# A change to a kernel

A Trainium2 kernel in raw Bass. Each change is traced through the code before it is run; then its result is given, and at the end why.

## The inputs

From the reference program:

~~~python
D_MODEL = 1024
BATCH = 1
SEQ = 256
DEPTH = 1
HEAD_DIM = 64
N_HEADS_A = D_MODEL // (2 * HEAD_DIM)
N_HEADS_B = D_MODEL // (2 * HEAD_DIM)
WIDTH_A = N_HEADS_A * HEAD_DIM
WIDTH_B = N_HEADS_B * HEAD_DIM
MIX_WIDTH = WIDTH_A + WIDTH_B
N_IDX_HEADS = 8
IDX_DIM = 64
TOPK_MAX = 256
D_FF = 2816
N_BUCKETS = 32
MAX_DISTANCE = 128
SPARSE_BLOCK = 32
SB_BLOCK = 128
N_SUBLAYERS = 3
N_MOD = 3 * N_SUBLAYERS
EPS = 1e-6
IN_SIZES = [WIDTH_A, WIDTH_A, WIDTH_A, N_IDX_HEADS * IDX_DIM, IDX_DIM, N_IDX_HEADS,
            WIDTH_B, WIDTH_B, WIDTH_B]
IN_COLS = sum(IN_SIZES)
IN_SPLITS = list(np.cumsum(IN_SIZES)[:-1])
DEPTH_2 = 2
N_A = DEPTH_2 // 2
N_B = DEPTH_2 - N_A
DIFF_HEADS = 8
DIFF_HEAD_DIM = 64
DIFF_V_DIM = 2 * DIFF_HEAD_DIM
DIFF_QK_WIDTH = DIFF_HEADS * 2 * DIFF_HEAD_DIM
DIFF_V_WIDTH = DIFF_HEADS * DIFF_V_DIM
MLA_HEADS = 8
MLA_NOPE = 128
MLA_ROPE = 64
MLA_V = 128
Q_LORA = 384
KV_LORA = 256
D_FF_2 = 4 * D_MODEL
ROPE_THETA = 10000.0
SUBLN_EPS = 1e-5
def setup_inputs(seed=0):
    out = dict(first_inputs(seed))
    for name, value in second_inputs(seed + 1).items():
        if name != "x":
            out[name + "_2"] = value
    return out
def setup_inputs(seed=0):
    import zlib
    import numpy as np
    out = dict(_drawn_inputs(seed))
    spreads = {}
    factors = {'g_out_b': 3.159,
     'attn_norm_g_2': 3.169,
     'lambda_q2_2': 8.0,
     'lambda_k2_2': 6.884,
     'subln_g_2': 4.569,
     'kv_in_norm_g_2': 8.0,
     'kv_norm_g_2': 8.0,
     'q_norm_g_2': 8.0,
     'mlp_norm_g_2': 2.743,
     'final_norm_g_2': 7.879,
     'lambda_q1_2': 6.194,
     'lambda_k1_2': 3.055}
    for name, (base, spread) in spreads.items():
        noise = np.random.default_rng([zlib.crc32(name.encode()), seed]).standard_normal(out[name].shape)
        drawn = base * np.exp(spread * noise) if base else spread * noise
        out[name] = __import__('jax').numpy.asarray(drawn.astype(out[name].dtype))
    for name, factor in factors.items():
        out[name] = (out[name] * factor).astype(out[name].dtype)
    return out
~~~

## The kernel

This version passes the check below. Parts that the changes do not touch are left out, as marked.

~~~python
from contextlib import ExitStack
import numpy as np
import concourse.bass as bass
from concourse import mybir
P = 128
D = 1024
T = 256
UW = 1024
CW = 2 * UW
NR = 5
NS = 5
NEG = -float(2 ** 100)
MASKED, TAKEN, BETWEEN = -1.0e38, -3.0e38, -2.0e38
EPS = 1e-6
DFF = 2816
# ... lines 16 to 39 left out
NEARLY = 256
LAST = 3
# ... lines 42 to 50 left out
def stream_plan():
    def spread(units, mods, wide=1.15):
        out, rest = [], [("ada", m) for m in mods for _ in range(8)]
# ... lines 54 to 60 left out
    def ffn(name, blocks, ups, made=0, ahead=0):
        units = []
# ... lines 63 to 68 left out
    rest = ffn("ffn0_", DFF // P, ("gate", "up"), 8)
# ... lines 70 to 86 left out
class Lane:
    def __init__(self, engine, sem):
        self.engine, self.sem = engine, sem
        self.count, self.seen = 0, {}
    def wait(self, *after):
        for a in after:
            for sem, value in ([a] if isinstance(a, tuple) else a or []):
                if self.seen.get(id(sem), 0) < value:
                    self.seen[id(sem)] = value
                    self.engine.wait_ge(sem, value)
    def do(self, op, *after):
        self.wait(*after)
        self.count += 1
        op(self.engine).then_inc(self.sem, 1)
        return self.sem, self.count
    def quiet(self, op, *after):
        self.wait(*after)
        op(self.engine)
    def load(self, out, in_, sem, value, *after):
        self.wait(*after)
        self.engine.dma_start(out, in_).then_inc(sem, 16)
        return sem, value
    def last(self):
# ... lines 110 to 112 left out
        self.ap, self.free = ap, []
# ... lines 114 to 119 left out
        room.free = list(after)
# ... lines 121 to 130 left out
class Side:
    def __init__(self, width, gap=2, cost=0):
        self.width, self.gap, self.cost, self.now = width, gap, cost, 0
        self.waiting, self.active = [], []
    def add(self, part, when=lambda: True):
        self.waiting.append((part, when))
# ... lines 137 to 144 left out
    def begin(self):
        for n, (part, when) in enumerate(self.waiting):
# ... lines 147 to 151 left out
    def nudge(self, time=1):
        self.now += time
        for _ in range(2):
            if self.active and self.active[0][0] <= self.now:
                self.advance(self.active.pop(0)[1])
            elif len(self.active) >= self.width or not self.begin():
                return
    def step(self, begin=True):
# ... lines 160 to 162 left out
        at, part = self.active.pop(0)
        self.now = max(self.now, at)
        self.advance(part)
def build(nc, stream, x, c_row, cols, const, g_post, rel, lam, final_g, out):
    plan = stream_plan()
    with ExitStack() as ctx:
# ... lines 169 to 176 left out
        tmp = sb("tmp", [P, 2, D])
# ... lines 178 to 194 left out
        dg = sb("dg", [P, 2, P])
# ... lines 196 to 203 left out
        pacc = ctx.enter_context(nc.psum_tensor("pacc", [P, 4, 512], F32))
        scratch = nc.dram_tensor("bias_rows", [8, 384], F32).ap()
        pe = Lane(nc.tensor, sem("s_pe"))
        act = Lane(nc.scalar, sem("s_act"))
        dve = Lane(nc.vector, sem("s_dve"))
# ... lines 209 to 212 left out
        fix = [Room(pacc[:, b, :]) for b in range(4)]
        def open_fix(first=False):
            banks.items[:] = fix + banks.items if first else banks.items + fix
        def close_fix():
            for b in fix:
# ... lines 218 to 228 left out
        ident, ones = const_of("ident"), const_of("ones")
        pos = {"chunk": 0, "unit": 0, "used": 0, "split": 0}
        freed, ready, raw_free = {}, {}, {}
        hold = []
# ... lines 233 to 240 left out
        s_cr, s_c, s_x, s_x1, s_k, s_late, s_rel = (sem("s_" + n) for n in ("cr", "c", "x", "x1", "k", "late", "rel"))
        crow = arena[0:1, 6144:7168]
        t_c = act.load(crow, c_row, s_cr, 16)
        t_const = act.load(cst[:, 0:NEARLY], const[:, 0:NEARLY], s_k, 16)
# ... lines 245 to 249 left out
        def ada_unit(m, src, arrived):
            k = ada["n"][m]
            ada["n"][m] += 1
            t = dve.do(lambda e: e.scalar_tensor_tensor(src, src, 1.0, silu_c[:, :], ALU.mult, ALU.mult,
# ... lines 254 to 256 left out
        def feed(until=None, limit=100):
            while not hold and limit and pos["unit"] < (until or len(plan)):
                limit -= 1
                n, w = pos["unit"], pos["split"]
                kind = plan[n][0]
                c = n // 2
                arrived = (s_raw[c % NR], 16 * (c // NR + 1))
                src = raw[:, c % NR, (n % 2) * UW:(n % 2 + 1) * UW]
                if kind == "ada":
                    raw_free[n] = ada_unit(plan[n][1], src, arrived)
                elif kind == "pad":
                    raw_free[n] = []
                else:
                    if w >= NS and w - NS not in freed:
                        return
                    s, room = w % NS, freed.get(w - NS, [])
                    t_hi = act.do(lambda e: e.activation(whi[:, s, :], src, ACT.Copy), arrived, room)
                    t_lo = dve.do(lambda e: e.tensor_tensor(wlo[:, s, :], src, whi[:, s, :].bitcast(F32),
                                                            ALU.subtract), arrived, room, t_hi)
                    ready[w] = raw_free[n] = [t_hi, t_lo]
                    pos["split"] += 1
# ... lines 278 to 283 stand in the diff
                n = pos["used"]
                assert weights[n] == name, (weights[n], name)
                pos["used"] += 1
                self.n, self.ready, s = n, ready[n], n % NS
                self.hi, self.lo = whi[:, s, :], wlo[:, s, :]
            def part(self, a, b):
                return self.hi[:, a:b], self.lo[:, a:b]
            def release(self, tok):
                freed[self.n] = [tok]
        def products(outs, after, signal=True, between=None):
            tok = None
            for n, (o, pairs, start, stop) in enumerate(outs):
                for k, (lt, rh, late) in enumerate(pairs):
                    pe.wait(after, late)
                    for j, (a, b) in enumerate(((0, 0), (0, 1), (1, 0))):
                        first, last = k == 0 and j == 0, k == len(pairs) - 1 and j == 2
                        def op(e):
                            return e.matmul(o, lt[a], rh[b], start=start and first, stop=stop and last)
                        if last and n == len(outs) - 1 and signal:
                            tok = pe.do(op)
                        else:
                            pe.quiet(op)
                    if between is not None and k % 4 == 3 and k < len(pairs) - 1:
                        between()
            return tok
        def put(o, lt, rh, start=False, stop=False, *after):
            pe.quiet(lambda e: e.matmul(o, lt, rh, start=start, stop=stop), *after)
        def put_last(o, lt, rh, start=False, *after):
            return pe.do(lambda e: e.matmul(o, lt, rh, start=start, stop=True), *after)
        def busy(n):
            b = banks.take()
            for k in range(n):
                tk = put_last(b.ap[:, 0:P], identr[:, :], identr[:, :], True, b.free)
            banks.give(b, tk)
        class Parts:
            def __init__(self, hi, lo, at={}):
                self.hi, self.lo, self.t, self.at, self.half = hi, lo, {}, at, {}
            def rows(self, k):
                if k in self.at:
                    return self.at[k]
                return self.hi[:, k, :], self.lo[:, k, :]
            def tokens(self, k, i):
                return tuple(a[:, i * P:(i + 1) * P] for a in self.rows(k))
        def block_T(o, unit, tiles, parts, after, between=None):
            pairs = [(unit.part(t * P, (t + 1) * P), parts.rows(k), parts.t[k]) for k, t in enumerate(tiles)]
            return products([(o, pairs, True, True)], [*unit.ready, *after], True, between)
        def last_units(names, meeting, cross, between=None):
            units, meets, done = [], [], [[None, None], [None, None]]
            order = [(n, 0, f) for n in range(LAST) for f in range(2)] + [(n, 1, f) for f in range(2) for n in range(LAST)]
            if not cross.halves:
                order = [(0, 0, 0), (0, 0, 1), (1, 0, 0), (1, 0, 1), (0, 1, 0), (2, 0, 0), (2, 0, 1), (1, 1, 0), (2, 1, 0),
                         (0, 1, 1), (1, 1, 1), (2, 1, 1)]
            for n, i, f in order:
                if n == len(units):
                    if n and between is not None:
                        between()
                    units.append(Unit(names[n]))
                    meets.append(meeting(n))
                meet, late = meets[n]
                done[i][f] = products([(fix[2 * i + f].ap, [(meet[i], units[n].part(f * 512, f * 512 + 512), late)],
                                        False, n == LAST - 1)], units[n].ready)
                if (i, f) == (1, 1):
                    units[n].release(done[1][1])
                if n == LAST - 1 and not cross.halves:
                    cross.part(i, f, done[i][f])
# ... lines 349 to 351 left out
        def rows_times(names, chunks, parts, beside=None, cross=None, between=None, lead=None):
            def pair(k):
                while k not in parts.t:
                    side.step()
                return [parts.tokens(k, i) for i in range(2)], parts.t[k]
            done, start = [[None, None], [None, None]], 0
            def unit_half(n, u, i, meet, late):
                after = list(u.ready)
                if n == 0:
                    after += fix[2 * i].free + fix[2 * i + 1].free
# ... lines 362 to 375 stand in the diff
                        elif n == 1:
                            lead()
                if beside:
                    beside()
            for n in range(start, len(names)):
                if cross is not None and n == len(names) - LAST:
                    hold.append(n)
                    return last_units(names[n:], lambda m: pair(chunks[n + m]), cross, between)
                meet, late = pair(chunks[n])
                u = Unit(names[n])
                for i in range(2):
                    unit_half(n, u, i, meet[i], late)
                    if between is not None:
                        between()
                u.release(done[1][1])
                if beside:
                    beside()
                feed()
            return done
# ... lines 395 to 397 left out
        def square_rows(i):
            t_sq.append(act.do(lambda e: e.activation(tmp[:, i, :], h[:, i, :], ACT.Square, accum_out=ssq[:, i:i + 1]),
# ... lines 400 to 413 left out
        t_idr = act.do(lambda e: e.activation(identr[:, :], ident, ACT.Copy), t_const)
        pe.wait(t_const, t_idr)
        half = mod[:, 39:40]
        t_half = pool.do(lambda e: e.memset(half, -0.5))
# ... lines 418 to 422 left out
        def power(r, v, t):
            w = v.shape[-1]
            ex = half if w == 1 else half.to_broadcast([P, w])
            return pool.do(lambda e: e.tensor_tensor(r, v, ex, ALU.pow), t, t_zero)
        def rstd(ssq, n, eps, *after):
            w = ssq.shape[-1]
            v, r = new_stat(w), new_stat(w)
            if isinstance(eps, float):
                t = dve.do(lambda e: e.tensor_scalar(v, ssq, 1.0 / n, eps, ALU.mult, ALU.add), *after)
            else:
                t = dve.do(lambda e: e.scalar_tensor_tensor(v, ssq, 1.0 / n, eps, ALU.mult, ALU.add), *after)
            return r, power(r, v, t)
        def normed(src, dst, n, eps, *after):
            ssq = new_stat()
            t = act.do(lambda e: e.activation(dst, src, ACT.Square, accum_out=ssq), *after)
            r, t = rstd(ssq, n, eps, t)
            return dve.do(lambda e: e.tensor_scalar(dst, src, r, None, ALU.mult), t)
        dg_free = {0: [], 1: []}
        def diagonal(i, r, *after):
            return dve.do(lambda e: e.tensor_scalar(dg[:, i, :], ident, r, None, ALU.mult), *after, dg_free[i])
        def turn(src, chunks, after, by=None):
# ... lines 444 to 456 left out
        def part_scaled(held, outs, *after):
            last = {}
# ... lines 459 to 465 left out
        def chunk_parts(parts, k, b, tk, s=None, *after, give=True):
# ... lines 467 to 529 left out
        class Crossing:
            halves = True
# ... lines 532 to 575 left out
            def norms(self, root=True):
                for i in range(2):
# ... lines 578 to 580 left out
                    t = dve.do(lambda e: e.scalar_tensor_tensor(v, self.p[i][:, 0:1], EPS, self.p[i][:, 1:2], ALU.add,
                                                                ALU.add), t)
# ... lines 583 to 586 left out
            def scale(self, i):
                r, t = self.r[i]
                self.rows[i] = []
                for f in range(2):
                    w = slice(f * 512, f * 512 + 512)
                    t = dve.do(lambda e: e.tensor_scalar(tmp[:, i, w], h[:, i, w], r, None, ALU.mult), t, self.new[i, f])
                    self.rows[i].append(t)
            def turn(self, i):
                rows = h if self.free else tmp
                self.held[i] = []
                for g in range(4):
                    b = banks.take()
                    for c in range(2):
                        k = 2 * g + c
                        tk = pe.do(lambda e: e.transpose(b.ap[:, c * P:(c + 1) * P], rows[:, i, k * P:(k + 1) * P], ident),
                                   self.rows[i][k // 4], b.free)
                    self.held[i].append((b, tk))
            def scaled(self, i, *pairs):
                w = slice(i * P, i * P + P)
                for g in pairs:
                    b, tk = self.held[i][g]
                    for n, (parts, scale, shift, after) in enumerate(self.outs):
                        for c in range(2):
                            k, o, z = 2 * g + c, b.ap[:, c * P:(c + 1) * P], self.zs(n)
                            if shift is None:
                                t = act.do(lambda e: e.activation(z[:, k, w], o, ACT.Copy, scale=scale(k)), tk, after())
                            else:
                                t = act.do(lambda e: e.activation(z[:, k, w], o, ACT.Identity, bias=shift(k),
                                                                  scale=scale(k)), tk, after())
# ... lines 616 to 620 left out
            def split(self, i, *pairs):
                for g in pairs:
                    for n, (parts, scale, shift, after) in enumerate(self.outs):
                        z = self.zs(n)[:, 2 * g:2 * g + 2, i * P:i * P + P]
                        hi, lo = (a[:, 2 * g:2 * g + 2, i * P:i * P + P] for a in (parts.hi, parts.lo))
                        t1 = dve.do(lambda e: e.tensor_copy(hi, z), self.z[n, i, g])
                        t2 = dve.do(lambda e: e.tensor_tensor(lo, z, hi.bitcast(F32), ALU.subtract), t1)
                        for k in (2 * g, 2 * g + 1):
                            parts.half[k, i] = [t1, t2]
                            if i:
                                parts.t[k] = parts.half[k, 0] + parts.half[k, 1]
# ... lines 632 to 640 left out
            def second(self, done):
                self.done[1] = done
                if self.free:
                    self.begin(1, 0)
                    self.begin(1, 1)
                    self.mean(1)
                    busy(10)
                    self.turn(0)
                    self.scaled(0, 0, 1, 2, 3)
                    self.split(0, 0, 1)
# ... lines 651 to 657 stand in the diff
                self.begin(1, 0)
                self.begin(1, 1)
                self.mean(1)
                busy(16)
                self.turn(0)
                self.scaled(0, 0, 1)
                self.split(0, 0)
                self.update(1, 0)
                self.update(1, 1)
                self.scaled(0, 2, 3)
                self.split(0, 1)
# ... lines 669 to 681 stand in the diff
        class Whole(Crossing):
            halves = False
            def part(self, i, f, tok):
                self.done.setdefault(i, {})[f] = tok
                self.update(i, f)
            def second(self, done):
                pass
            def finish(self, first=False, limit=100):
                four = [banks.take() for _ in range(4)]
                held = fix[0:2] + four + fix[2:4] if first else four + fix
                tok = {}
                for i, c in ([(0, c) for c in range(7)] + [(1, c) for c in range(4)] + [(0, 7)] +
                             [(1, c) for c in range(4, 8)]):
                    tok[c, i] = pe.do(lambda e: e.transpose(held[c].ap[:, i * P:(i + 1) * P], h[:, i, c * P:(c + 1) * P],
                                                            ident), self.rows[i][c // 4], held[c].free)
                part_scaled([(b, tok[c, 1]) for c, b in enumerate(held)],
                            [(parts, scale) for parts, scale, _, _ in self.outs])
                hold.clear()
                close_fix()
                feed(None, limit)
        class Ending(Crossing):
            def final(self, i, f):
                w = slice(f * 512, f * 512 + 512)
                self.gated[i, f] = dve.do(lambda e: e.tensor_tensor(tmp[:, i, w], h[:, i, w], fg[:, w], ALU.mult),
# ... lines 706 to 713 left out
            def write(self, i):
                r, t = self.r[i]
                a, b = tmp[:, i, 0:512], tmp[:, i, 512:1024]
                t0 = act.do(lambda e: e.activation(a, a, ACT.Copy, scale=r), t, self.gated[i, 0])
                t1 = dve.do(lambda e: e.tensor_scalar(b, b, r, None, ALU.mult), t, self.gated[i, 1])
# ... lines 719 to 731 left out
        def hidden_steps(j, gate, up, held, tk):
# ... lines 733 to 739 left out
            t = dve.do(lambda e: e.tensor_tensor(hm[:, m, :], sg[:, m, :], up, ALU.mult), t, hid[m])
            for b in held:
                if b in fix:
# ... lines 743 to 746 left out
            t1 = act.do(lambda e: e.activation(hi, hm[:, m, :], ACT.Copy), t, free)
# ... lines 748 to 754 left out
        def first_two(names, parts, lag):
            held, units = [banks.take(), banks.take()], [Unit(n) for n in names]
# ... lines 757 to 767 left out
        def rows_first(name, parts, lead):
            rows = arena[:, 10752:11776].rearrange("p (i w) -> p i w", i=2)
            done, ts = rows_times([(name + "r", k) for k in range(8)], range(8), parts, lead=lead), []
            for i in range(2):
                gate, up = fix[2 * i], fix[2 * i + 1]
                t = act.do(lambda e: e.activation(rows[:, i, :], gate.ap, ACT.Silu), done[i])
                t = dve.do(lambda e: e.tensor_tensor(rows[:, i, :], rows[:, i, :], up.ap, ALU.mult), t, done[i])
                gate.free, up.free = [t], [t]
                ts.append(t)
            def turned():
                now = {}
                for n, (hi, lo) in enumerate(((hhi, hlo), (mhi, mlo))):
                    b = banks.take()
                    for i in range(2):
                        for c in range(2):
                            j = 2 * n + c
                            tk = pe.do(lambda e: e.transpose(b.ap[:, c * T + i * P:c * T + i * P + P],
                                                             rows[:, i, j * P:(j + 1) * P], ident), ts[i], b.free)
                    z = b.ap.rearrange("p (c t) -> p c t", c=2)
                    free = hid["free"].pop(2 * n) + hid["free"].pop(2 * n + 1)
                    t1 = act.do(lambda e: e.activation(hi[:, 0:2, :], z, ACT.Copy), tk, free)
# ... lines 789 to 794 left out
        def feed_forward(name, blocks, gated, parts, cross, extra=None, made=(), ahead=None, turned=None):
            now = dict(enumerate(made))
            hid["ring"] = 8 if gated else 5
            steps = ffn_steps(blocks, len(made), 1 if gated else 2) if turned is None else ffn_steps(blocks, 4, 1, 2)
            for what, j in steps[:-LAST]:
                if what == "pair" and j == 5 and turned is not None:
                    now.update(turned())
                if what == "down":
# ... lines 803 to 805 left out
                    for i in range(2):
                        outs = [(fix[2 * i + f].ap, [(hidden_tokens(ps, i), u.part(f * 512, f * 512 + 512), pt)],
                                 j == 0, False) for f in range(2)]
                        after = list(u.ready)
                        if j == 0:
                            after += fix[2 * i].free + fix[2 * i + 1].free
                        done.append([products([o], after) for o in outs])
                    u.release(done[1][1])
                    hid["free"][ps] = [done[1][1]]
                    feed()
                elif j == 0:
                    (b0, b1), (t0, t1) = first_two([(name + "gate", 0), (name + "up", 0)] if gated else
                                                   [(name + "up", 0), (name + "up", 1)], parts, 0 if gated else 5)
# ... lines 819 to 823 left out
                    feed()
                elif j not in now:
                    b = banks.take()
                    for n, w in enumerate(("gate", "up") if gated else ("up",)):
                        u = Unit((name + w, j))
                        tk = block_T(b.ap[:, n * T:(n + 1) * T], u, range(8), parts, b.free)
# ... lines 830 to 832 left out
                    feed()
                    if j == blocks - 1:
                        hold.append(j)
# ... lines 836 to 839 left out
            last = range(blocks - LAST, blocks)
            last_units([(name + "down", n) for n in last],
                       lambda m: ([hidden_tokens(now[last[m]][0], i) for i in range(2)], now[last[m]][1]), cross)
            for n in last:
                hid["free"][now[n][0]] = [pe.last()]
        n1 = Parts(nhi, nlo)
        sc = [mod[:, 0:8], mod[:, 16:24]]
# ... lines 847 to 863 stand in the diff
            t_shift = dve.do(lambda e: e.tensor_tensor(sh[0][:, 0:1], adac[:, 0:1], b_shift[:, 0:1], ALU.add),
                             ada["done"][0, 0], t_cols)
            t_scale = dve.do(lambda e: e.scalar_tensor_tensor(sc[0][:, 0:1], adac[:, 8:9], g_pre[:, 0:1], gain[:, 0:1],
                                                              ALU.mult, ALU.add), ada["done"][1, 0], t_gain)
            return t_shift, t_scale
        def columns(k):
            t_shift = act.do(lambda e: e.activation(sh[0][:, k:k + 1], adac[:, k:k + 1], ACT.Identity,
                                                    bias=col("b_ada", k)), ada["done"][0, k], t_cols)
            t_scale = act.do(lambda e: e.activation(sc[0][:, k:k + 1], adac[:, 8 + k:9 + k], ACT.Identity,
                                                    bias=gain[:, k:k + 1], scale=col("g_pre", k)),
                             ada["done"][1, k], t_gain)
            return t_shift, t_scale
        def rest_of_rows():
            for c in range(1, 8):
                o, tk = zs[c]
                z = wk[:, 0:6, :].rearrange("p a b -> p (a b)")[:, c * T:(c + 1) * T]
                t = act.do(lambda e: e.activation(z, o, ACT.Copy), tk)
                fix[c // 2].free = [t]
                zs[c] = (z, t)
        by_column = [[(j, n) for n in range(2) for j in range(8)]] * 7 + [[(j, n) for j in range(8) for n in range(2)]]
# ... lines 884 to 889 stand in the diff
                feed(3)
# ... lines 891 to 901 stand in the diff
            for four in range(4):
                some = order[4 * four:4 * four + 4]
                passes = [(p, jn) for jn in some for p in ((0, 0), (1, 0), (0, 1))]
                if k == 0:
                    passes = [(p, jn) for p in ((0, 0), (0, 1), (1, 0)) for jn in some]
                left = {jn: 3 for jn in some}
                for (a, c), (j, n) in passes:
                    b, u = held[j], units[n]
                    w, o = u.part(j * P, (j + 1) * P), b.ap[:, n * T:(n + 1) * T]
                    pe.wait([u.ready[a]], [n1.t[k][c]], b.free if k == 0 else [])
                    left[j, n] -= 1
                    first, last = k == 0 and n == 0 and left[j, n] == 2, k == 7 and n == 1 and left[j, n] == 0
                    def op(e):
                        return e.matmul(o, w[a], x[c], start=first, stop=last)
                    done = left[j, n] == 0 and j == [a for a, m in order if m == n][-1]
                    if done or last:
# ... lines 918 to 920 left out
                        if last:
# ... lines 922 to 928 left out
        hold.clear()
        gate_turned[:] = [t_scale]
        feed()
# ... lines 932 to 944 left out
        def modulations(now=False):
            if todo and (todo[0][0], 7) in ada["done"]:
                seen.append(0)
                if now or len(seen) > 2:
                    seen.clear()
                    todo.pop(0)[1]()
                    if not now:
                        feed()
        s_sc, s_tab = sem("s_sc"), sem("s_tab")
        staged, table = arena[:, 6144:8192], arena[:, 10496:12544]
        def constants_and_table():
# ... lines 956 to 961 left out
            for lane in (pe, dve, pool):
                lane.wait(t_late)
            for c in range(3):
                s = float(c != 1)
                t_cau = act.do(lambda e: e.activation(causalr[:, c, :], const_of("causal"), ACT.Copy, scale=s), t_late)
                t_str = act.do(lambda e: e.activation(strictr[:, c, :], const_of("strict"), ACT.Copy, scale=s), t_late)
            yield
            yield
            pe.wait(t_cau, t_str)
            b = banks.take()
            tk = put_last(b.ap[0:8, 0:384], wk[0:32, 7, 0:8], const_of("bucket", 32), True, t_rel, b.free)
            t = act.do(lambda e: e.activation(wk[0:8, 6, :], b.ap[0:8, 0:384], ACT.Copy), tk)
# ... lines 974 to 994 left out
        cross = Crossing([(n1, lambda c: sc[1][:, c:c + 1], lambda c: sh[1][:, c:c + 1],
                           lambda: [got["sh1"], got["sc1"]])], 0, lambda: got["g0"], with_ln)
# ... lines 997 to 1002 left out
        side = Side(5)
# ... lines 1004 to 1007 left out
        def halved(o, b, s, after, turn=0):
# ... lines 1009 to 1150 left out
        done = rows_times([("in_v", k) for k in range(8)], range(8), n1, modulations, lead=cross.lead)
# ... lines 1152 to 1164 left out
        for i in range(2):
            b = banks.take()
            pairs = [(n1.tokens(k, i), u.part(k * 72, k * 72 + 72), []) for k in range(8)]
# ... lines 1168 to 1184 left out
        rest = [2]
        def ripe(*js):
            return all(j in t_q and side.now - born[j] >= rest[0] for j in js)
# ... lines 1188 to 1210 left out
        def half_out(a, chunk, t_in, junk):
            ts = half_norms(a, t_in, junk)
# ... lines 1213 to 1216 left out
        for hh in range(8):
# ... lines 1218 to 1220 left out
        for hh in range(8):
# ... lines 1222 to 1253 left out
        cross = Crossing([(n1, lambda c: sc[0][:, c:c + 1], lambda c: sh[0][:, c:c + 1],
                           lambda: [got["sh2"], got["sc2"]])], 1, lambda: got["g1"], with_silu)
# ... lines 1256 to 1265 left out
        cross = Crossing([(n1, lambda c: col("attn_g", c), None, list)], 0, lambda: got["g2"], with_ln)
        feed_forward("ffn1_", DFF // P, True, n1, cross, modulations, (), other_gates, turned)
        early.close()
        n2 = Parts(sb("n2hi", [P, 8, T], F32R), sb("n2lo", [P, 8, T], F32R))
# ... lines 1270 to 1291 left out
        def roped(o, b, tk, s, cos=cos, sin=sin, t_tables=None):
# ... lines 1293 to 1303 left out
            else:
                t = [dve.do(lambda e: e.tensor_tensor(o[q, c, :], xb.ap[q, :], yb.ap[q, :], ALU.add), t, t0)
                     for c, q in enumerate(lohi)]
# ... lines 1307 to 1318 left out
        done = rows_times([("v", k) for k in range(8)], range(8), n1, during_v, lead=cross.lead)
        l4, lp = lrow.rearrange("p (a d) -> p a d", a=4), arena[:, 10496:10624].rearrange("p (a d) -> p a d", a=2)
        t = dve.do(lambda e: e.tensor_tensor(lp, l4[:, 0:4:2, :], l4[:, 1:4:2, :], ALU.mult), t_l)
        ls, le, nl = new_stat(2), new_stat(2), new_stat(1)
        t = dve.do(lambda e: e.tensor_reduce(ls, lp, AX_X, ALU.add), t)
# ... lines 1324 to 1327 left out
        for i in range(2):
            for f in range(2):
                t = copied_by(vd[:, i, f * 512:f * 512 + 512], fix[2 * i + f].ap, f, cross.r[i], done[i])
                fix[2 * i + f].free = [t]
# ... lines 1332 to 1335 left out
        def diff_head(hh):
            parts, held = [], [banks.take(), banks.take()]
            for b in held:
                masked(b, causalr)
            for c, b in enumerate(held):
                put(b.ap[:, 0:P], qT[:, 2 * hh + c, 0:P], kT[:, hh, 0:P], False, False, t_q[hh], t_q[8 + hh])
                tk = put_last(b.ap[:, P:3 * P], qT[:, 2 * hh + c, P:T], kT[:, hh, :])
                ex = rooms.take()
                sm, t_e = softmax_exp(b.ap, ex, tk)
                banks.give(b, *t_e)
                parts.append((ex, sm, t_e))
            (x0, s0, t0), (x1, s1, t1) = parts
            r0, r1 = new_stat(2), new_stat(2)
            t0 = dve.do(lambda e: e.reciprocal(r0, s0), t0)
            t1 = dve.do(lambda e: e.reciprocal(r1, s1), t1)
            t1 = dve.do(lambda e: e.tensor_scalar(r1, r1, nl, None, ALU.mult), t1, t_nl)
            ts = []
            for i in range(2):
                a, w = widths(i)
                t = dve.do(lambda e: e.tensor_scalar(x0.ap[:, a:a + w], x0.ap[:, a:a + w], r0[:, i:i + 1], None,
                                                     ALU.mult), t0)
                ts.append(dve.do(lambda e: e.scalar_tensor_tensor(x0.ap[:, a:a + w], x1.ap[:, a:a + w], r1[:, i:i + 1],
                                                                  x0.ap[:, a:a + w], ALU.mult, ALU.add), t, t1))
            rooms.give(x1, *ts)
            yield 4
            pt, t = transpose_p(x0, ts)
            yield
            b, tk = times_v(pt, [vd[:, i, P * hh:P * hh + P] for i in range(2)], P, t, t_v)
            ov, ds, ssq = rooms.take(), rooms.take(), new_stat(2)
            for i in range(2):
                to = (ov, ds)[i]
                t = act.do(lambda e: e.activation(to.ap[:, 2 * P:3 * P], b.ap[:, i * P:i * P + P], ACT.Square,
                                                  accum_out=ssq[:, i:i + 1]), tk, to.free)
            r, t = rstd(ssq, P, 1e-5, t)
            for i in range(2):
                t_ov = dve.do(lambda e: e.tensor_scalar(ov.ap[:, i * P:i * P + P], b.ap[:, i * P:i * P + P], r[:, i:i + 1],
                                                        None, ALU.mult), t, ov.free)
            banks.give(b, t_ov)
            rooms.give(ds, t)
            yield 4
            b = banks.take()
            for i in range(2):
                tk = pe.do(lambda e: e.transpose(b.ap[:, i * P:i * P + P], ov.ap[:, i * P:i * P + P], ident), t_ov, b.free)
            rooms.give(ov, tk)
# ... lines 1380 to 1387 stand in the diff
        for hh in range(8):
            for g in (0, 8):
                if hh == 7:
                    banks.retire(fix[2:4] if g else fix[0:2])
                b = banks.take()
                u = Unit(("qk", g + hh))
                tk = block_T(b.ap[:, 0:T], u, range(8), n1, b.free, side.nudge)
                u.release(tk)
                rope = roped(kT[:, hh, :] if g else qT[:, 2 * hh:2 * hh + 2, :], b, tk, 1.0 if g else 0.125, *by_r)
                next(rope)
                feed()
                side.nudge()
                side.soon(rope_end(g + hh, rope))
# ... lines 1401 to 1407 stand in the diff
            def extra():
                steps.append(0)
                if len(steps) == 8:
                    cross.norms(False)
            return extra
        cross, was = Whole([(n1, lambda c: col("kv_in_g", c), None, list),
                            (n2, lambda c: col("attn_g", 8 + c), None, list)], factor=cross), cross
# ... lines 1415 to 1417 left out
        t_diag = diagonals_of(cross)
        eps_of = []
        for i in range(2):
            e_, (v, t) = new_stat(), cross.v[i]
# ... lines 1422 to 1443 stand in the diff
            if (name, f) == ("dq", 3):
                ckv, cq = Parts(hhi, hlo), Parts(mhi, mlo)
                part_scaled(turn(tmp[:, :, 0:T], 2, t_ckv), [(ckv, lambda c: col("kv_g", c))])
            feed()
# ... lines 1448 to 1456 stand in the diff
        u.release(tk)
        qn, kn, vm, qr = view(6144, 8, T), view(2048, 8, T), view(4096, 2, D), padded[:, 0:8, :]
# ... lines 1459 to 1465 stand in the diff
            for g in range(2):
                b = banks.take()
                for c in range(2):
                    k = 4 * g + 2 * c
                    tk = block_T(b.ap[:, c * T:(c + 1) * T], u, (k, k + 1), ckv, b.free)
                n = 4 * f + 2 * g
                if n == 0:
                    t_kr = next(rope)
                t = copied(kn[:, n:n + 2, :], b.ap.rearrange("p (c t) -> p c t", c=2), g, tk)
# ... lines 1475 to 1480 stand in the diff
        t_v = []
        for i in range(2):
            for f in range(2):
                t = copied(vm[:, i, f * 512:f * 512 + 512], fix[2 * i + f].ap, f, done[i])
                fix[2 * i + f].free = [t]
                t_v.append(t)
        open_fix()
        scale = 192.0 ** -0.5
        t_qn, t_qr, t_a = {}, {}, []
        t_q = t_qr
        def latent_head(hh):
            b = banks.take()
            masked(b, causalr)
            for i in range(2):
                a, w = widths(i)
                put(b.ap[:, a:a + w], qn[:, hh, P * i:P * i + P], kn[:, hh, 0:w], False, False, t_qn[hh], t_kn[hh])
            put(b.ap[:, 0:P], qr[:, hh, 0:P], kr[:, 0:P], False, False, t_qr[hh // 2], t_kr)
# ... lines 1498 to 1503 left out
            for i in range(2):
                a, w = widths(i)
                t = dve.do(lambda e: e.tensor_scalar(ex.ap[:, a:a + w], ex.ap[:, a:a + w], rs[:, i:i + 1], None,
                                                     ALU.mult), t)
# ... lines 1508 to 1511 left out
            v = [vm[:, i, P * hh:P * hh + P] for i in range(2)]
            put(b.ap[:, 0:T], v[0], pt.ap[:, 0:T], True, False, t, t_v, b.free)
            tk = put_last(b.ap[:, P:T], v[1], pt.ap[:, T:3 * P])
            rooms.give(pt, tk)
# ... lines 1516 to 1522 stand in the diff
        units, pend = [], None
        for n, blk in enumerate(UQ_ORDER):
            if n == len(UQ_ORDER) - 3:
                banks.retire(fix)
            b = banks.take()
            for k in range(3):
                m = 3 * n + k
                if m % 8 == 0:
                    units.append(Unit(("uq", m // 8)))
                u = units[m // 8]
                w = (m % 8) * P
                tk = products([(b.ap[:, 0:T], [(u.part(w, w + P), cq.rows(k), cq.t[k])], k == 0, k == 2)],
                              [*u.ready, *b.free])
                if m % 8 == 7 or m == 35:
                    u.release(tk)
                    feed()
                if k == 1:
                    if pend is not None and blk % 2 and blk < 8:
                        t_qr[pend[0]], born[pend[0]] = next(pend[1]), side.now
                        pend = None
                    side.nudge(0.72)
            if blk < 8:
                born[8 + blk], t_qr[8 + blk] = side.now, []
                t_qn[blk] = t = (act.do(lambda e: e.activation(qn[:, blk, :], b.ap[:, 0:T], ACT.Copy, scale=scale), tk)
                                 if blk % 2 else
                                 dve.do(lambda e: e.tensor_scalar(qn[:, blk, :], b.ap[:, 0:T], scale, None, ALU.mult), tk))
                banks.give(b, t)
            else:
                rope = roped(qr[:, 2 * (blk - 8):2 * (blk - 8) + 2, :], b, tk, scale)
                next(rope)
                pend = (blk - 8, rope)
            side.nudge(0.36)
        while banks.leaving:
            side.step(False)
# ... lines 1557 to 1559 left out
        cross = Whole([(n1, lambda c: col("mlp_g", 8 + c), None, list)])
        rows_times([("o_b", k) for k in range(8)], range(8), o2, None, cross, lambda: side.nudge(1.4))
        t_fg = sp.load(fg, bass.AP(tensor=final_g.tensor, offset=final_g.offset, ap=[[0, P], [1, D]]), s_fg, 16,
                       pe.last(), act.last(), dve.last())
        cross.finish()
        feed_forward("mlp1_", DFF2 // P, False, n1, Ending([], factor=cross), norms_later(cross))
        for s_ in s_o:
            sp.wait((s_, 16))
        assert pos["used"] == len(weights), (pos, len(weights))
def constants():
    c = np.zeros((P, NCONST), np.float32)
    def put(name, a):
        s, e = CONST[name]
        c[:a.shape[0], s:e] = a
    i = np.arange(P)
    put("ident", np.eye(P))
# ... lines 1576 to 1581 left out
    put("rot", r)
    put("flip", np.eye(P)[::-1])
    put("tri", (i[:, None] >= i[None, :]).astype(np.float32))
    put("ones", np.ones((P, P)))
    put("causal", np.where(i[None, :] > i[:, None], NEG, 0.0))
    put("strict", np.where(i[:, None] >= i[None, :], NEG, 0.0))
    inv = (np.float32(10000.0) ** (-np.arange(0, 64, 2, dtype=np.float32) / np.float32(64))).astype(np.float32)
    ang = (np.arange(T, dtype=np.float32)[:, None] * inv[None, :]).astype(np.float32)
    put("cos", np.cos(ang).astype(np.float32).T[i % 32])
    put("sin", np.sin(ang).astype(np.float32).T[i % 32])
    t = np.arange(T)
    m = np.where(t[None, :] > t[:, None], MASKED, 0.0)
    put("topk", m.reshape(2, P, T).transpose(1, 0, 2).reshape(P, 2 * T))
# ... lines 1595 to 1604 left out
def lay_out(v):
# ... lines 1606 to 1652 left out
    def put(name, a):
        a = np.asarray(a).reshape(-1, P).T
        cols[:, COLS[name]:COLS[name] + a.shape[1]] = a
# ... lines 1656 to 1689 left out
~~~

## The check

Each version is built for the chip and then run in the instruction-level simulator with its race detector on. The run must end, and the outputs must be finite and agree with the reference within bounds. A version can fail by a data race, a semaphore race, a deadlock, NaN or inf, wrong values, a read of memory that it has not written, or a refusal by the build. The simulator fills memory that was never written with NaN and refuses most reads of bytes that still belong to an earlier tile.

## Change 1, to the kernel above

~~~diff
--- before.py
+++ after.py
@@ -278,6 +278,10 @@
                 pos["unit"] += 1
                 if n % 2:
                     load_chunk()
+        def one_unit():
+            hold.clear()
+            feed(limit=1)
+            hold.append(0)
         class Unit:
             def __init__(self, name):
                 feed()
@@ -362,14 +366,28 @@
                 for f in range(2):
                     done[i][f] = products([(fix[2 * i + f].ap, [(meet, u.part(f * 512, (f + 1) * 512), late)],
                                             n == 0, n == len(names) - 1)], after)
+            def unit_passes(n, u, i, meet, late, order):
+                after = [[late[0], u.ready[0]], [u.ready[1]] if order[1] == (0, 1) else [late[1]],
+                         [late[1]] if order[1] == (0, 1) else [u.ready[1]]]
+                for j, (a, b) in enumerate(order):
+                    pe.wait(after[j])
+                    for f in range(2):
+                        if n == 0 and j == 0:
+                            pe.wait(fix[2 * i + f].free)
+                        w, o = u.part(f * 512, f * 512 + 512), fix[2 * i + f].ap
+                        if j < 2:
+                            put(o, meet[a], w[b], n == 0 and j == 0)
+                        else:
+                            done[i][f] = pe.do(lambda e: e.matmul(o, meet[a], w[b], start=False, stop=False))
             if lead is not None:
-                units, start = [], 4
+                units, start = [], 3
                 for i in range(2):
                     for n in range(start):
                         if i == 0:
                             units.append(Unit(names[n]))
                         k = chunks[n]
-                        unit_half(n, units[n], i, parts.tokens(k, i), parts.half[k, i])
+                        unit_passes(n, units[n], i, parts.tokens(k, i), parts.half[k, i],
+                                    ((0, 0), (0, 1), (1, 0)) if n == 0 else ((0, 0), (1, 0), (0, 1)))
                         if i:
                             units[n].release(done[1][1])
                             feed()
@@ -651,7 +669,7 @@
                     self.update(1, 0)
                     self.update(1, 1)
                     self.split(0, 2, 3)
-                    hold.clear()
+                    one_unit()
                     return
                 self.ends(0)
                 self.scale(0)
@@ -669,13 +687,13 @@
                 self.ends(1)
                 self.split(0, 2)
                 self.scale(1)
+                one_unit()
                 self.split(0, 3)
-                hold.clear()
             def lead(self):
-                feed(limit=1)
                 self.turn(1)
                 self.scaled(1, 0, 1, 2, 3)
                 self.split(1, 0)
+                hold.clear()
                 feed(limit=1)
                 self.split(1, 1, 2, 3)
                 feed()
@@ -847,17 +865,16 @@
         sh = [mod[:, 8:16], mod[:, 24:32]]
         gain = mod[:, 40:48]
         g_pre, b_shift, b_scale = (cl[:, COLS[n] + a:COLS[n] + a + 8] for n, a in (("g_pre", 0), ("b_ada", 0), ("b_ada", 8)))
-        busy(10)
         r, t = rstd(ssq, D, EPS, t_sq)
-        ts = [diagonal(i, r[:, i:i + 1], t, t_const) for i in range(2)]
+        ts = [dve.do(lambda e: e.tensor_scalar(tmp[:, 0, :], h[:, 0, :], r[:, 0:1], None, ALU.mult), t),
+              act.do(lambda e: e.activation(tmp[:, 1, :], h[:, 1, :], ACT.Copy, scale=r[:, 1:2]), t)]
         t_gain = dve.do(lambda e: e.scalar_tensor_tensor(gain, b_scale, 1.0, g_pre, ALU.add, ALU.mult), t_cols)
         zs = []
         for c in range(8):
             for i in range(2):
                 o = fix[c // 2].ap[:, (c % 2) * T + i * P:(c % 2) * T + i * P + P]
-                tk = pe.do(lambda e: e.matmul(o, h[:, i, c * P:(c + 1) * P], dg[:, i, :], start=True, stop=True), ts[i])
+                tk = pe.do(lambda e: e.transpose(o, tmp[:, i, c * P:(c + 1) * P], ident), ts[i])
             zs.append((fix[c // 2].ap[:, (c % 2) * T:(c % 2) * T + T], tk))
-        dg_free[0] = dg_free[1] = [tk]
         zs = [(o, zs[c | 1][1]) for c, (o, _) in enumerate(zs)]
         held = fix + [banks.take() for _ in range(4)]
         def first_columns():
@@ -884,6 +901,7 @@
         by_column[0] = [(j, n) for a in (4, 0) for n in range(2) for j in range(a, a + 4)]
         made = []
         for k in range(8):
+            hold.clear()
             feed(4 * k + 2)
             t_shift, t_scale = columns(k) if k else first_columns()
             if k == 0:
@@ -891,11 +909,11 @@
             for _ in shifted_chunk(k, zs[k], n1, sc[0][:, k:k + 1], sh[0][:, k:k + 1], t_shift, t_scale, by_act=True,
                                    lane=pool if 0 < k < 7 else dve):
                 pass
-            feed(4 * k + 4 if k < 7 else 34)
-            if k == 7:
-                hold.append(k)
+            feed(4 * k + 4)
             if k == 0:
                 rest_of_rows()
+            feed(4 * k + 8 if k < 7 else 34)
+            hold.append(k)
             units = [Unit(("ffn0_fg", k)), Unit(("ffn0_fu", k))]
             x = n1.rows(k)
             order = by_column[k]
@@ -1380,8 +1398,12 @@
             chunk_parts(n2, hh, b, tk, g8, t_g8)
         side = Side(5)
         born.clear()
+        halves = []
+        def between_halves():
+            halves.append(0)
+            side.nudge()
         for hh in range(8):
-            side.add(diff_head(hh), lambda hh=hh: ripe(hh, 8 + hh))
+            side.add(diff_head(hh), lambda hh=hh: ripe(hh, 8 + hh) and (hh < 6 or len(halves) > 1))
         def rope_end(at, rope):
             t_q[at], born[at] = next(rope), side.now
             yield
@@ -1401,7 +1423,7 @@
         while banks.leaving:
             side.step(False)
         cross = Whole([(n1, lambda c: col("mlp_g", c), None, list)])
-        rows_times([("o_a", k) for k in range(8)], range(8), n2, None, cross, side.nudge)
+        rows_times([("o_a", k) for k in range(8)], range(8), n2, None, cross, between_halves)
         cross.finish()
         def norms_later(cross):
             steps = []
@@ -1422,22 +1444,27 @@
             eps_of.append((e_, dve.do(lambda e: e.tensor_scalar(e_, v, EPS, None, ALU.mult), t)))
         feed()
         widths_kv, acc_of = {"dkv": (n1, 4, T, 0), "dq": (n2, 2, 384, 2)}, {}
+        def low_of(name, i):
+            return fix[i].ap[:, T:2 * T] if name == "dkv" else fix[2 + i].ap[:, 0:384]
         def low(name, f, u, i, last):
             parts, per, width, at = widths_kv[name]
-            b = fix[at + i]
+            b, o = fix[at + i], low_of(name, i)
             pairs = [(parts.tokens(per * f + k, i), u.part(k * width, (k + 1) * width), parts.t[per * f + k])
                      for k in range(per)]
-            acc_of[name, i] = products([(b.ap[:, 0:width], pairs, f == 0, f == last)], [*u.ready, *b.free])
-        def low_norm(done, accs, width, at):
+            acc_of[name, i] = products([(o, pairs, f == 0, f == last)],
+                                       [*u.ready, *(b.free if name == "dq" else [])])
+        def low_norm(done, name, accs, width, at):
             ts = []
             for i in range(2):
                 eps, t = eps_of[i]
-                t = normed(accs[i].ap[:, 0:width], tmp[:, i, at:at + width], width, eps, done[i], t)
+                t = normed(low_of(name, i), tmp[:, i, at:at + width], width, eps, done[i], t)
                 accs[i].free = [t]
                 ts.append([t])
             return ts
         for name, f, last in [("dkv", f, 1) for f in range(2)] + [("dq", f, 3) for f in range(4)]:
             u = Unit((name, f))
+            if (name, f) == ("dq", 2):
+                hold.append(0)
             for i in range(2):
                 low(name, f, u, i, last)
             u.release(pe.last())
@@ -1448,9 +1475,10 @@
             if (name, f) == ("dq", 1):
                 by_r = scaled_tables(t_diag, 11264)
             if (name, f) == ("dkv", 1):
-                t_ckv = low_norm([acc_of["dkv", i] for i in range(2)], fix[0:2], T, 0)
+                t_ckv = low_norm([acc_of["dkv", i] for i in range(2)], "dkv", fix[0:2], T, 0)
         done_q = [acc_of["dq", i] for i in range(2)]
-        t_cq = low_norm(done_q, fix[2:4], 384, 512)
+        t_cq = low_norm(done_q, "dq", fix[2:4], 384, 512)
+        one_unit()
         b = banks.take()
         u = Unit(("dkr", 0))
         tk = block_T(b.ap[:, 0:T], u, range(8), n1, b.free)
@@ -1459,7 +1487,7 @@
         kr = arena[:, 8192:8448]
         rope = roped(kr, b, tk, 1.0, *by_r)
         next(rope)
-        feed()
+        one_unit()
         t_kn = []
         for f in range(2):
             u = Unit(("ukn", f))
@@ -1475,6 +1503,7 @@
                 banks.give(b, t)
                 t_kn += [t, t]
             u.release(tk)
+            hold.clear()
             feed()
         part_scaled(turn(tmp[:, :, 512:896], 3, t_cq), [(cq, lambda c: col("q_g", c))])
         done = rows_times([("ukv", k) for k in range(2)], range(2), ckv)
@@ -1516,7 +1545,7 @@
             chunk_parts(o2, hh, b, tk)
         o2 = Parts(nhi, nlo)
         side = Side(5, 2, 0.8)
-        rest[0] = 2.5
+        rest[0] = 4
         born.clear()
         for hh in range(8):
             side.add(latent_head(hh), lambda hh=hh: hh in t_qn and ripe(8 + hh, hh // 2))
~~~

### Trace

1. The hunks, in order.
   - `one_unit` adds a helper that clears `hold`, feeds one plan unit and sets `hold` again.
   - `unit_passes` puts three matmul passes into `fix[2i]` and `fix[2i+1]`; `start` goes from 4 to 3.
   - `second` calls `one_unit()` at its end or just before its last split, and `lead` clears `hold` after the first split.
   - The opening drops `busy(10)` and `diagonal`, scales `h` into `tmp`, and transposes into `fix`.
   - The k loop moves `feed` and holds on every k.
   - `between_halves` gates heads 6 and 7.
   - `low_of` moves dkv to columns T:2T of `fix[0:2]` and drops `b.free` for dkv.
   - `hold` is set at dq 2, with `one_unit` calls after it; `rest[0]` becomes 4.

2. `unit_passes` tokens. `late = parts.half[k, i] = [t1, t2]` (hi, lo), and `u.ready = [t_hi, t_lo]`. Order (0,0),(0,1),(1,0) gives waits `[late0, ready0]`, `[ready1]`, `[late1]`; pass (0,1) multiplies `meet[0]` by `w[1]` and needs `ready1`. Order (0,0),(1,0),(0,1) gives `[late1]` and then `[ready1]`. Each pass finds its operand waited for. `pe.wait(after[j])` takes a list of tuples, which `Lane.wait` accepts.

3. `unit_passes` accumulation. `put(o, ..., n == 0 and j == 0)` starts each bank once: `fix[0]` and `fix[1]` at i = 0, `fix[2]` and `fix[3]` at i = 1. Each start waits on that bank's `free`. The third pass sets `done[i][f]`; n = 0 to 2 never stop, and the later loop runs n = 3 to 7, whose `unit_half` stops at n = 7. All eight units are summed once, and `release(done[1][1])` follows the last matmul reading unit n, since matmuls on the PE queue complete in program order.

4. Could a `Unit` be missing while `hold` is set? `Unit` reads `ready[n]`, so an unsplit unit would break the build. `last_units` has three units in use out of NS = 5, which leaves room for two further split units, and `one_unit` may add a third once a slot is freed. Names 0 and 1 are needed before `lead()` runs at i = 0, n = 1. `lead` then does `hold.clear()` and feeds, and name 2 comes after it. For i = 1, `half[0..2, 1]` come from `self.split(1, 0)` and `self.split(1, 1, 2, 3)`. The exact step list of `ffn_steps` is left out; with three downs last, the count holds.

5. Opening. `tmp[:, 0, :]` and `tmp[:, 1, :]` were the Square outputs of ACT. Their rewrites wait on `t`, the Pool power result, which follows `rstd` on `t_sq`, so the old writes have landed. `tk = pe.do(... transpose(o, tmp[...], ident), ts[i])` waits on the writer of each row block, and PE already waited on `t_const`. The operands are SBUF and the output is PSUM. Readers still take `zs[c | 1][1]`, the token of the bank's second chunk. Nothing printed needs `dg_free` from the removed line: it stays `[]`, and the removed diagonals were the earlier users of `dg`.

6. k = 0: clear, `feed(2)`, `feed(3)`, `feed(4)`, `feed(8)`, hold. A middle trip, k = 3: `feed(14)`, `feed(16)`, `feed(20)`. k = 7: `feed(30)`, `feed(32)`, `feed(34)`, hold. Each trip uses two units; two current and two ahead fit five slots. If no slot is free `feed` returns, and the next trip clears `hold` before `columns` asks for its ada entries. After the loop the existing `hold.clear()` reopens the stream.

7. Heads 6 and 7. The gate needs `len(halves) > 1`. `between` runs after each `unit_half`, so trip n = 0 gives two entries. Trip n = 0 needs `n2.t[0]`, from head 0, which is ungated. `pair(6)` and `pair(7)` come later, in `last_units`. The cycle that a gate on its own consumer would make is absent. The `while banks.leaving` loop uses `step(False)` on parts already started, and unstarted heads hold no banks.

8. dq hold. `Unit(("dq", 2))` feeds before `hold.append(0)`; with dq 1 released, dq 2, dq 3, dkr, ukn 0 and ukn 1 fill five slots. dq 3, dkr and both ukn units therefore exist under `hold`. `one_unit` adds at most one more each time, and the ukn loop ends with `hold.clear()` before ukv.

9. dkv is the sharpest place. The first matmul into `o = fix[i].ap[:, T:2 * T]`, i = 0, f = 0, waits only on `u.ready` and `n1.t[0]`. `Whole.finish` puts transposes into columns 0:T of `fix` banks, and `part_scaled` makes both n1 and n2 from them. Can a matmul write columns 256:512 of `fix[0]` while an n2 evacuation still reads columns 0:256? The bytes are disjoint, so no operand is overwritten. `start=True` clears written-bits over the bank but not data, so a late reader keeps its values. The Trainium skill does state that PE writes and engine reads of one bank and quadrant at once collide, whatever the columns.

10. Whether that overlap occurs turns on three things. One is the call in lines 1415 to 1417, whose `first` argument decides which chunks sit in `fix[0:2]`. Another is the engine order inside `part_scaled` and `chunk_parts`. The last is whether dkv 0 was split before the evacuations; if it was split after them, `u.ready` counts on ACT and DVE cover every earlier read there. The first two are left out. Step 4's count makes an early split plausible, so the bank question stays open; a byte-level race is excluded by the column move.

11. dkv's later life. `low_norm` reads the same `low_of(name, i)` slice after `done[i]`, width 256, within the 512 columns. It writes `tmp[:, i, 0:256]`, while dq writes 512:896. `accs[i].free = [t]` then guards ukv's reuse of the banks. dq keeps `b.free` and columns 0:384.

12. `rest[0] = 4` only delays latent heads. `step` raises `now` to the next active time; its idle branch is left out. The printed `nudge` calls (0.72, 0.36, 1.4) advance `now` as well.

13. Weighing. Slots, tokens, start flags and the new `tmp` reads close on printed lines. The riskiest access is the dkv write beside columns 0:T of the same bank. `return fix[i].ap[:, T:2 * T] if name == "dkv"` keeps the bytes apart, and no printed line establishes a concurrent bank access. The forecast is a pass, with a PSUM bank conflict at dkv as the main danger.

Verdict before the run: it passes the check (chance of passing: 62 in 100).

### Result

The version failed with a data race.

~~~text
PsumBankConflict: PSUM bank conflict (core 0): PE WRITE(pacc) and the earlier Activation READ(pacc) both use PSUM bank 4, partitions 0-31, and nothing orders them: the earlier instruction is Activation instruction #766 and engine PE is only synchronized with Activation instructions through #764.
Prior Instruction I-10955 : ACT Activation wait:S[s_dve]>=955 out=[dt.float32r@n2hi_set:[[2048, 128], [1, 256]]] in=[dt.float32@pacc_set:[[2048, 128], [1, 256]], 0, dt.float32@cl_set+104:[[151, 128], [1, 1]], 0] func=ActivationFunctionType.Copy  update:S[s_act]++1
Current Instruction I-11053 :  PE Matmult wait:S[s_dve]>=955 out=[dt.float32@pacc_set+256:[[2048, 128], [1, 256]]] in=[dt.float32r@whi_set:[[5120, 128], [1, 256]], dt.float32r@nhi_set:[[2048, 128], [1, 128]]] start_tensor_calc=True stop_tensor_calc=False tile_size=(128, 128) tile_position=(0, 0) 
~~~

## Trying a fix

Steps 9 and 10 left this collision open: `low` for dkv writes pacc+256 in bank 4 knowing Activation only through #764, while #766 still reads columns 0:256 into n2hi. The dropped `b.free` was that order. The repair must restore it and can keep T:2T.

~~~diff
--- before.py
+++ after.py
@@ -1453,5 +1453,5 @@
                      for k in range(per)]
             acc_of[name, i] = products([(o, pairs, f == 0, f == last)],
-                                       [*u.ready, *(b.free if name == "dq" else [])])
+                                       [*u.ready, *b.free])
         def low_norm(done, name, accs, width, at):
             ts = []
~~~

The version before the change waited on `b.free` for the same banks and passed, so its tokens very likely cover every evacuation of `fix[0]` and `fix[1]`, #766 included. The wait points back to reads already issued, so it closes no cycle and adds no space. What remains is a second fault, hidden so far, in the new `hold` calls or the later heads, which this run may not have reached. A pass is the likelier outcome. Chance of passing: 86 in 100.

The patched version passed the check.

The pass confirms that waiting on `b.free` orders the dkv matmul after the earlier reads of its bank; the patched version was not run on a chip. That the list covers every evacuation rests on left-out lines. The patch cures the fault and keeps columns T:2T. It gives up the early start of dkv beside the n2 evacuations of `fix[0:2]`. The other hunks passed together, and none was tested alone. No other place to mend shows in the printed lines.

## Why change 1 failed

The deciding rule, in the message and on the Trainium skill's PSUM page, counts bank and 32-partition quadrant; disjoint columns do not help. Before the change, `[*u.ready, *b.free]` protected the bank for both names. The n1 tokens in `parts.t[0]`, for which the first dkv matmul waits, do not cover the later read for n2.

A run on a chip would go wrong when the two overlap: the skill reports `PSUM_COLLISION`, with mostly wrong data for the reader.

The trace in hindsight. Steps 9 and 10 reached the right place and rule, and step 13 gave them away: "no printed line establishes a concurrent bank access". That turns the burden round. Two accesses of one bank and quadrant from different engines are safe only if something orders them, and the diff deletes what did, `*b.free`. Step 13 then rested the pass on `return fix[i].ap[:, T:2 * T] if name == "dkv"`, which keeps bytes apart but not banks, against the rule that step 9 had just stated. Step 9's own "so a late reader keeps its values" is also too strong: uncleared data does not save a read that collides with the matmul.

Step 10 left the order hanging on whether dkv 0 was split after the evacuations. The printed code already raised the alarm: `finish` clears `hold` and calls `feed` only after `part_scaled`, so a unit split before the hold carries older ACT counts. Also, `outs` of that `Whole` names n1 and n2 from one bank, while dkv waits for n1 alone.

The patched version kept the column move and passed with the bank wait back, so the missing wait was the fault.

To carry over. When a change moves a matmul to unused columns of a PSUM bank and drops the bank's free tokens, list every other engine's remaining reads and writes of that bank and quadrant. Require that something orders each of them against the matmul, including the reads that feed a second consumer; one wait may cover several.
